# Rework of the one-column path of the reciprocal square root helper used in the closing normalisation

A Trainium2 kernel in Tile, reviewed for correctness before it was run.

## The reference

~~~python
import math
import jax, jax.numpy as jnp
from jax import lax
import numpy as np
D_MODEL = 1024
BATCH = 1
SEQ = 512
DEPTH = 1
HEAD_DIM = 64
SB_HEADS = 8
SW_HEADS = 8
SW_KV_HEADS = 2
SW_GROUP = SW_HEADS // SW_KV_HEADS
WINDOW = 128
BLOCK = 128
D_FF = 4 * D_MODEL
PLE_DIM = 256
N_BUCKETS = 32
MAX_DISTANCE = 128
EPS = 1e-6
SB_W = SB_HEADS * HEAD_DIM
SW_QW = SW_HEADS * HEAD_DIM
SW_KVW = SW_KV_HEADS * HEAD_DIM
IN_COLS = 3 * SB_W + SW_QW + 2 * SW_KVW + 2 * D_MODEL
kernel_name = "stick_breaking_swa_sink_hybrid_block"
def rmsnorm(x, g):
    xf = x.astype(jnp.float32)
    r = lax.rsqrt(jnp.mean(xf * xf, axis=-1, keepdims=True) + EPS)
    return (xf * r).astype(x.dtype) * g
def t5_causal_bucket(dist):
    max_exact = N_BUCKETS // 2
    d = jnp.maximum(dist, 0)
    df = jnp.maximum(d, 1).astype(jnp.float32)
    large = max_exact + (jnp.log(df / max_exact) / math.log(MAX_DISTANCE / max_exact)
                         * (N_BUCKETS - max_exact)).astype(jnp.int32)
    large = jnp.minimum(large, N_BUCKETS - 1)
    return jnp.where(d < max_exact, d, large)
def stick_breaking_attention(q, k, v):
    b_, s_, h_, dh = q.shape
    nb = s_ // BLOCK
    scale = dh ** -0.5
    qb = q.reshape(b_, nb, BLOCK, h_, dh).transpose(1, 0, 3, 2, 4)
    kpos = jnp.arange(s_)
    def one_block(args):
        qblk, n = args
        z = jnp.einsum('bhqd,bshd->bhqs', qblk, k).astype(jnp.float32) * scale
        qpos = n * BLOCK + jnp.arange(BLOCK)
        causal = kpos[None, :] < qpos[:, None]
        log_beta = jax.nn.log_sigmoid(z)
        log_1mb = jnp.where(causal, jax.nn.log_sigmoid(-z), 0.0)
        suffix = lax.cumsum(log_1mb, axis=3, reverse=True) - log_1mb
        a = jnp.where(causal, jnp.exp(log_beta + suffix), 0.0)
        return jnp.einsum('bhqs,bshd->bqhd', a.astype(v.dtype), v)
    o = lax.map(one_block, (qb, jnp.arange(nb)))
    return o.transpose(1, 0, 2, 3, 4).reshape(b_, s_, h_ * dh)
def sliding_window_sink_attention(q, k, v, sinks, bias):
    b_, s_ = q.shape[:2]
    nb = s_ // BLOCK
    scale = HEAD_DIM ** -0.5
    qb = q.reshape(b_, nb, BLOCK, SW_KV_HEADS, SW_GROUP, HEAD_DIM)
    pad = jnp.zeros((b_, BLOCK, SW_KV_HEADS, HEAD_DIM), k.dtype)
    kp = jnp.concatenate([pad, k], axis=1).reshape(b_, nb + 1, BLOCK, SW_KV_HEADS, HEAD_DIM)
    vp = jnp.concatenate([pad, v], axis=1).reshape(b_, nb + 1, BLOCK, SW_KV_HEADS, HEAD_DIM)
    kb = jnp.concatenate([kp[:, :-1], kp[:, 1:]], axis=2)
    vb = jnp.concatenate([vp[:, :-1], vp[:, 1:]], axis=2)
    s = jnp.einsum('bnqkgd,bnskd->bnkgqs', qb, kb).astype(jnp.float32) * scale + bias
    i = jnp.arange(BLOCK)[:, None]
    j = jnp.arange(2 * BLOCK)[None, :]
    dist = BLOCK + i - j
    band = (dist >= 0) & (dist < WINDOW)
    key_abs = (jnp.arange(nb)[:, None, None] - 1) * BLOCK + j[None]
    valid = band[None] & (key_abs >= 0)
    s = jnp.where(valid[None, :, None, None], s, -jnp.inf)
    sink = sinks.astype(jnp.float32).reshape(SW_KV_HEADS, SW_GROUP)[None, None, :, :, None, None]
    m = jnp.maximum(jnp.max(s, axis=-1, keepdims=True), sink)
    e = jnp.exp(s - m)
    denom = jnp.sum(e, axis=-1, keepdims=True) + jnp.exp(sink - m)
    pr = (e / denom).astype(v.dtype)
    o = jnp.einsum('bnkgqs,bnskd->bnqkgd', pr, vb)
    return o.reshape(b_, s_, SW_HEADS * HEAD_DIM)
def window_bias(rel_bias):
    i = jnp.arange(BLOCK)[:, None]
    j = jnp.arange(2 * BLOCK)[None, :]
    dist = BLOCK + i - j
    bias = rel_bias[t5_causal_bucket(dist)]
    return bias.transpose(2, 0, 1).reshape(SW_KV_HEADS, SW_GROUP, BLOCK, 2 * BLOCK)
def setup_inputs(seed: int = 0) -> dict:
    key = jax.random.key(seed)
    ks = jax.random.split(key, 20)
    f32 = jnp.float32
    def nrm(k, shape, fan_in):
        return jax.random.normal(k, shape, f32) * (fan_in ** -0.5)
    return {
        "x": jax.random.normal(ks[0], (BATCH, SEQ, D_MODEL), f32),
        "p": jax.random.normal(ks[1], (DEPTH, BATCH, SEQ, PLE_DIM), f32),
        "w_in": nrm(ks[2], (DEPTH, D_MODEL, IN_COLS), D_MODEL),
        "w_up_a": nrm(ks[3], (DEPTH, SB_W, D_MODEL), SB_W),
        "w_up_b": nrm(ks[4], (DEPTH, SW_QW, D_MODEL), SW_QW),
        "w_o": nrm(ks[5], (DEPTH, D_MODEL, D_MODEL), D_MODEL),
        "w_ff1": nrm(ks[6], (DEPTH, D_MODEL, D_FF), D_MODEL),
        "w_ff2": nrm(ks[7], (DEPTH, D_FF, D_MODEL), D_FF),
        "w_pe": nrm(ks[8], (DEPTH, PLE_DIM, D_MODEL), PLE_DIM),
        "w_pg": nrm(ks[9], (DEPTH, D_MODEL, D_MODEL), D_MODEL),
        "g_mix": 1.0 + 0.01 * jax.random.normal(ks[10], (DEPTH, D_MODEL), f32),
        "g_mlp": 1.0 + 0.01 * jax.random.normal(ks[11], (DEPTH, D_MODEL), f32),
        "g_pe": 1.0 + 0.01 * jax.random.normal(ks[12], (DEPTH, D_MODEL), f32),
        "g_final": 1.0 + 0.01 * jax.random.normal(ks[13], (D_MODEL,), f32),
        "sinks": 0.5 * jax.random.normal(ks[14], (DEPTH, SW_HEADS), f32),
        "rel_bias": 0.5 * jax.random.normal(ks[15], (N_BUCKETS, SW_HEADS), f32),
    }
def reference(x, p, w_in, w_up_a, w_up_b, w_o, w_ff1, w_ff2, w_pe, w_pg,
              g_mix, g_mlp, g_pe, g_final, sinks, rel_bias):
    b_, s_, _ = x.shape
    bias = window_bias(rel_bias)
    o1 = SB_W
    o2 = o1 + SB_W
    o3 = o2 + SB_W
    o4 = o3 + SW_QW
    o5 = o4 + SW_KVW
    o6 = o5 + SW_KVW
    o7 = o6 + D_MODEL
    for i in range(DEPTH):
        h = rmsnorm(x, g_mix[i])
        proj = h @ w_in[i]
        q_a = proj[..., :o1].reshape(b_, s_, SB_HEADS, HEAD_DIM)
        k_a = proj[..., o1:o2].reshape(b_, s_, SB_HEADS, HEAD_DIM)
        v_a = proj[..., o2:o3].reshape(b_, s_, SB_HEADS, HEAD_DIM)
        q_b = proj[..., o3:o4].reshape(b_, s_, SW_HEADS, HEAD_DIM)
        k_b = proj[..., o4:o5].reshape(b_, s_, SW_KV_HEADS, HEAD_DIM)
        v_b = proj[..., o5:o6].reshape(b_, s_, SW_KV_HEADS, HEAD_DIM)
        gate_a = proj[..., o6:o7]
        gate_b = proj[..., o7:]
        y_a = stick_breaking_attention(q_a, k_a, v_a) @ w_up_a[i]
        y_b = sliding_window_sink_attention(q_b, k_b, v_b, sinks[i], bias) @ w_up_b[i]
        merged = jax.nn.sigmoid(gate_a) * y_a + jax.nn.sigmoid(gate_b) * y_b
        x = x + merged @ w_o[i]
        h = rmsnorm(x, g_mlp[i])
        x = x + jnp.square(jax.nn.relu(h @ w_ff1[i])) @ w_ff2[i]
        pe = p[i] @ w_pe[i]
        x = x + pe * jax.nn.sigmoid(rmsnorm(x, g_pe[i]) @ w_pg[i])
    return rmsnorm(x, g_final)
_first_inputs = setup_inputs
def setup_inputs(seed=0):
    import zlib
    import numpy as np
    out = dict(_first_inputs(seed))
    spreads = {}
    factors = {}
    for name, (base, spread) in spreads.items():
        noise = np.random.default_rng([zlib.crc32(name.encode()), seed]).standard_normal(out[name].shape)
        drawn = base * np.exp(spread * noise) if base else spread * noise
        out[name] = __import__('jax').numpy.asarray(drawn.astype(out[name].dtype))
    for name, factor in factors.items():
        out[name] = (out[name] * factor).astype(out[name].dtype)
    return out
_narrow_inputs = setup_inputs
def setup_inputs(seed=0):
    out = dict(_narrow_inputs(seed))
    wider = {'g_mix': 12.0, 'g_mlp': 7.61, 'g_pe': 12.0, 'g_final': 6.2, 'sinks': 12.0}
    for name, times in wider.items():
        mean = out[name].mean()
        out[name] = (mean + times * (out[name] - mean)).astype(out[name].dtype)
    return out
_drawn_inputs = setup_inputs
def setup_inputs(seed=0):
    import zlib
    import numpy as np
    out = dict(_drawn_inputs(seed))
    spreads = {}
    factors = {'g_pe': 3.916}
    for name, (base, spread) in spreads.items():
        noise = np.random.default_rng([zlib.crc32(name.encode()), seed]).standard_normal(out[name].shape)
        drawn = base * np.exp(spread * noise) if base else spread * noise
        out[name] = __import__('jax').numpy.asarray(drawn.astype(out[name].dtype))
    for name, factor in factors.items():
        out[name] = (out[name] * factor).astype(out[name].dtype)
    return out
~~~

## The kernel before

This version passed the check below.

~~~python
import math
from contextlib import ExitStack
import numpy as np
import concourse.bass as bass
import concourse.tile as tile
from concourse import mybir
from concourse.masks import make_identity
from concourse._compat import with_exitstack
F32 = mybir.dt.float32
F32R = mybir.dt.float32r
I32 = mybir.dt.int32
AF = mybir.ActivationFunctionType
ALU = mybir.AluOpType
P = 128
S = 512
D = 1024
HD = 64
DFF = 4096
PLE = 256
NT = S // P
KD = D // P
U = 1024
EPS = 1e-6
NEG = -1.0e30
QS = HD ** -0.5
N_BUCKETS = 32
MAX_DISTANCE = 128
WARM = 8
QA, KA, VA, QB, KB, VB, GA, GB = 0, 512, 1024, 1536, 2048, 2176, 2304, 3328
SB_OFF = {3: 0, 2: 512, 0: 896, 1: 1024}
SB_W = 1280
@with_exitstack
def trunk(ctx, tc, xT_in, x_in, pT_in, w_in, w_up_a, w_up_b, w_o, w_ff1, w_ff2, w_pe, w_pg, g_final, pack, scratch, out):
    nc = tc.nc
    cpool = ctx.enter_context(tc.tile_pool(name="cpool", bufs=1))
    wpool = ctx.enter_context(tc.tile_pool(name="wpool", bufs=1))
    hpool = ctx.enter_context(tc.tile_pool(name="hpool", bufs=1))
    bpool = ctx.enter_context(tc.tile_pool(name="bpool", bufs=2))
    tpool = ctx.enter_context(tc.tile_pool(name="tpool", bufs=4))
    mixing = ExitStack()
    spool = mixing.enter_context(tc.tile_pool(name="spool", bufs=1))
    apool = mixing.enter_context(tc.tile_pool(name="apool", bufs=4))
    pspool = ctx.enter_context(tc.tile_pool(name="pspool", bufs=1, space=bass.MemoryType.PSUM))
    slots = {"h": 16, "x": 8, "a": 8, "qk": 12, "w": 12, "t": 4}
    banks = {"p": 3, "z": 2, "at": 2, "o": 1}
    def f32(ap):
        return ap.bitcast(F32)
    def slot(name, tag, dt=F32):
        return (hpool if tag in "hx" else spool).tile([P, S], dt, tag=tag, name=name, bufs=slots[tag])
    def pair(name, tag):
        return slot(name + "h", tag, F32R), slot(name + "l", tag, F32R)
    def big(name, i, dt=F32R):
        return bpool.tile([P, 2048], dt, tag=f"big{i}", name=name, bufs=2)
    def small(name, n):
        return tpool.tile([P, n], F32, tag=f"t{n}", name=name)
    def bank(name, tag="p"):
        return pspool.tile([P, S], F32, tag=tag, name=name, bufs=banks[tag])
    def split(hi, lo, src, g=None):
        if g is None:
            nc.scalar.copy(hi, src)
            nc.vector.tensor_tensor(lo, src, f32(hi), op=ALU.subtract)
        else:
            nc.scalar.activation(hi, src, AF.Copy, scale=g)
            nc.vector.scalar_tensor_tensor(lo, src, g, f32(hi), op0=ALU.mult, op1=ALU.subtract)
    count = [0]
    def unit(src, n, dest=None):
        count[0] += 1
        i = count[0]
        raw = wpool.tile([P, U], F32, tag="raw", name=f"wr{i}", bufs=4)
        nc.sync.dma_start(raw, src)
        hi, lo = dest or [wpool.tile([P, U], F32R, tag=f"w{e}", name=f"w{e}{i}", bufs=3) for e in ("hi", "lo")]
        split(hi, lo, raw)
        return [b.rearrange("p (k c) -> p k c", c=n) for b in (hi, lo)]
    def mm3(ps, ahi, alo, bhi, blo, start, stop, more=False):
        nc.tensor.matmul(ps, ahi, bhi, start=start, stop=False, skip_group_check=more)
        nc.tensor.matmul(ps, ahi, blo, start=False, stop=False, skip_group_check=more)
        nc.tensor.matmul(ps, alo, bhi, start=False, stop=stop, skip_group_check=more)
    def columns(ps, w, acts, c=0, start=True, stop=True):
        whi, wlo = w
        n = len(acts)
        for k, (hi, lo) in enumerate(acts):
            mm3(ps, whi[:, k, c:c + P], wlo[:, k, c:c + P], hi, lo, start and k == 0, stop and k == n - 1)
    def rsqrt(name, v, n):
        y = small(name + "y", n)
        t = small(name + "t", n)
        w = small(name + "w", n)
        ts, tt = nc.vector.tensor_scalar, nc.vector.tensor_tensor
        def residue():
            if n == 1:
                nc.vector.scalar_tensor_tensor(w, y, v, y, op0=ALU.mult, op1=ALU.mult)
            else:
                tt(w, y, y, op=ALU.mult)
                tt(w, w, v, op=ALU.mult)
        ts(y.bitcast(I32), v.bitcast(I32), -0.5, 0x5F1FFFF9, op0=ALU.mult, op1=ALU.add)
        residue()
        ts(t, w, -0.703952253, 0.703952253 * 2.38924456, op0=ALU.mult, op1=ALU.add)
        tt(y, y, t, op=ALU.mult)
        residue()
        ts(t, w, 0.375, -1.25, op0=ALU.mult, op1=ALU.add)
        if n == 1:
            ts(t, t, w, 1.875, op0=ALU.mult, op1=ALU.add)
        else:
            tt(t, t, w, op=ALU.mult)
            ts(t, t, 1.875, None, op0=ALU.add)
        tt(y, y, t, op=ALU.mult)
        return y
    def rsqrt_mean(name, ss, n):
        v = small(name + "v", n)
        nc.vector.tensor_scalar(v, ss, 1.0 / D, EPS, op0=ALU.mult, op1=ALU.add)
        return rsqrt(name, v, n)
    ident = cpool.tile([P, P], F32, name="ident")
    ones = cpool.tile([P, P], F32, name="ones")
    nc.vector.memset(ones, 1.0)
    warm = small("warm", 1)
    nc.scalar.activation(warm, ones[:, 0:1], AF.Exp)
    wps = bank("warm", "o")
    for i in range(WARM):
        nc.tensor.matmul(wps[:, :P], ones, ones, start=True, stop=True)
    pk = cpool.tile([P, 32], F32, name="pk")
    nc.scalar.dma_start(pk, pack[:, 0:32])
    hot = slot("hot", "w")
    nc.gpsimd.dma_start(hot[:, 0:136], pack[:, 32:168])
    sink = pk[:, 24:32]
    def gcol(i, k):
        return pk[:, 8 * i + k:8 * i + k + 1]
    make_identity(nc, ident)
    def row_bcast(name, r):
        d = slot(name + "d", "t")
        for t in range(NT):
            nc.vector.tensor_scalar(d[:, t * P:(t + 1) * P], ident, r[:, t:t + 1], None, op0=ALU.mult)
        ps = bank(name + "ps", "o")
        nc.tensor.matmul(ps, ones, d, start=True, stop=True)
        rb = spool.tile([P, S], F32, tag="rb", name=name)
        nc.vector.tensor_copy(rb, ps)
        return rb
    def mean_rsqrt(name, accs):
        ps = bank(name + "ss", "o")
        for t in range(NT):
            for i, acc in enumerate(accs):
                nc.tensor.matmul(ps[:, 2 * t:2 * t + 1], acc[:, t * P:(t + 1) * P], ones[:, 0:1],
                                 start=(i == 0), stop=(i == len(accs) - 1))
        return rsqrt_mean(name, ps.rearrange("p (a b) -> p a b", b=2)[:, 0:4, 0], 4)
    xk = [slot(f"xk{k}", "x") for k in range(KD)]
    h1 = [pair(f"h1_{k}", "h") for k in range(KD)]
    with tc.manual_schedule(engines={mybir.EngineType.Activation, mybir.EngineType.DVE}):
        kv = [[wpool.tile([P, U], dt, tag=tag, name=f"kv{tag}{i}", bufs=n) for tag, dt, n in
               (("raw", F32, 4), ("whi", F32R, 3), ("wlo", F32R, 3))] for i in range(2)]
        def some(i, h):
            raw, hi, lo = [b[:, h * S:(h + 1) * S] for b in kv[i]]
            nc.sync.dma_start(raw, w_in[i][:, h * S:(h + 1) * S])
            split(hi, lo, raw)
        some(0, 0)
        for k in range(KD):
            nc.sync.dma_start(xk[k], xT_in[k * P:(k + 1) * P, :])
            split(*h1[k], xk[k], gcol(0, k))
            if k in (0, 2, 3):
                some(*{0: (1, 0), 2: (0, 1), 3: (1, 1)}[k])
        wk, wv = [[b.rearrange("p (k c) -> p k c", c=P) for b in t[1:]] for t in kv]
        wq0 = unit(w_in[2], P)
        sq = []
        for k in range(KD):
            sq.append(slot(f"s1sq{k}", "w"))
            nc.scalar.activation(sq[k], xk[k], AF.Square)
            if k % 4:
                e = nc.gpsimd if k < 4 else nc.vector
                e.tensor_tensor(sq[k // 4 * 4], sq[k // 4 * 4], sq[k], op=ALU.add)
        wq1 = unit(w_in[3], P)
        r1 = cpool.tile([P, 4], F32, name="r1")
        nc.vector.tensor_copy(r1, mean_rsqrt("r1", [sq[0], sq[4]]))
        rb = row_bcast("rb1", r1)
    kps = bank("kb")
    columns(kps, wk, h1)
    vps = bank("vb")
    columns(vps, wv, h1)
    qps = []
    for i in range(4):
        qps.append(bank(f"qb{i}", ("p", "z", "z", "at")[i]))
        columns(qps[i], (wq0, wq1)[i] if i < 2 else unit(w_in[2 + i], P), h1)
    bps = bank("bps", "o")
    nc.tensor.matmul(bps[:8, :P], hot[:N_BUCKETS, 128:136], hot[:N_BUCKETS, 0:P], start=True, stop=True)
    cvec = slot("cvec", "w")[:8]
    nc.gpsimd.memset(cvec, NEG)
    nc.vector.tensor_copy(cvec[:, P - 1:2 * P - 1], bps[:8, :P])
    nc.gpsimd.dma_start(scratch, cvec)
    hank = []
    for i in range(4):
        h = slot(f"hank{i}", "a").rearrange("p (a b) -> p a b", a=2)
        nc.gpsimd.dma_start(h, bass.AP(scratch.tensor, scratch.offset + 2 * i * S, [[1, P], [S, 2], [1, 256]]))
        hank.append(h)
    def scaled(t, ps, row):
        nc.vector.tensor_tensor(t, ps, row, op=ALU.mult)
        return t
    def q_stack(name, ps, tag):
        t = scaled(slot(name + "t", "t"), ps, rb)
        e = slot(name + "e", tag, F32R)
        o = slot(name + "o", tag, F32R)
        nc.scalar.mul(e[0:64], t[0:64], QS)
        nc.scalar.mul(o[64:128], t[64:128], QS)
        nc.vector.scalar_tensor_tensor(e[64:128], t[0:64], QS, f32(e[0:64]), op0=ALU.mult, op1=ALU.subtract)
        nc.vector.scalar_tensor_tensor(o[0:64], t[64:128], QS, f32(o[64:128]), op0=ALU.mult, op1=ALU.subtract)
        return e, o
    def k_dup(name, ps, tag):
        t = scaled(slot(name + "t", "t"), ps, rb)
        e = slot(name + "e", tag, F32R)
        o = slot(name + "o", tag, F32R)
        nc.scalar.copy(e[0:64], t[0:64])
        nc.scalar.copy(o[64:128], t[64:128])
        nc.scalar.copy(e[64:128], t[0:64])
        nc.scalar.copy(o[0:64], t[64:128])
        return t, e, o
    t, kbe, kbo = k_dup("kb", kps, "a")
    kle = slot("kble", "a", F32R)
    klo = slot("kblo", "a", F32R)
    for a, b in ((0, 64), (64, 128)):
        nc.vector.tensor_tensor(kle[a:b], t[0:64], f32(kbe[0:64]), op=ALU.subtract)
        nc.vector.tensor_tensor(klo[a:b], t[64:128], f32(kbo[64:128]), op=ALU.subtract)
    kb_hi, kb_lo = (kbe, kbo), (kle, klo)
    t = scaled(slot("vbt", "t"), vps, rb)
    ps = bank("vbT", "o")
    for i in range(NT):
        nc.tensor.transpose(ps[:, i * P:(i + 1) * P], t[:, i * P:(i + 1) * P], ident)
    ps = ps.rearrange("p (s c) -> p s c", s=NT)
    vb = cpool.tile([P, NT, 2, 2, HD], F32R, tag="vb", name="vb")
    for kv in range(2):
        src = ps[:, :, kv * HD:(kv + 1) * HD]
        split(vb[:, :, kv, kv, :], vb[:, :, kv, 1 - kv, :], src)
    qb = []
    for i in range(4):
        qb += q_stack(f"qb{i}", qps[i], "x")
    va2 = [big(f"va{i}", 0).rearrange("p (s a b c d) -> p s a b c d", s=2, a=4, b=2, c=2) for i in range(2)]
    va = [va2[t // 2][:, t % 2] for t in range(NT)]
    ob_hi = big("ob_hi", 1)
    ob_lo = big("ob_lo", 1)
    def sliding(n):
        nk = 256 if n else 128
        per = S // nk
        k0 = (n - 1) * P if n else 0
        m = small(f"m{n}", 8)
        acc = small(f"acc{n}", 8)
        e_of = {}
        for kv in range(2):
            s = apool.tile([P, SB_W], F32, tag="sb", name=f"s{n}_{kv}")
            for h0 in range(4 * kv, 4 * kv + 4, per):
                ps = bank(f"z{n}_{h0}", "z")
                for h in range(h0, h0 + per):
                    c = (h - h0) * nk
                    lhs = qb[h][:, n * P:(n + 1) * P]
                    nc.tensor.matmul(ps[:, c:c + nk], lhs, kb_hi[kv][:, k0:k0 + nk], start=True, stop=False)
                    nc.tensor.matmul(ps[:, c:c + nk], lhs, kb_lo[kv][:, k0:k0 + nk], start=False, stop=True)
                for h in range(h0, h0 + per):
                    c = (h - h0) * nk
                    e_of[h] = s[:, (h % 4) * nk:(h % 4 + 1) * nk]
                    nc.vector.tensor_tensor_reduce(
                        e_of[h], ps[:, c:c + nk], hank[h // 2][:, h % 2, nk - 1::-1], 1.0, sink[:, h:h + 1],
                        ALU.add, ALU.max, accum_out=m[:, h:h + 1])
        neg = small(f"neg{n}", 8)
        nc.vector.tensor_scalar(neg, m, -1.0, None, op0=ALU.mult)
        es = small(f"es{n}", 8)
        nc.vector.tensor_tensor(es, sink, neg, op=ALU.add)
        nc.scalar.activation(es, es, AF.Exp)
        for h in range(8):
            nc.scalar.activation(e_of[h], e_of[h], AF.Exp, bias=neg[:, h:h + 1], accum_out=acc[:, h:h + 1])
        nc.vector.tensor_tensor(acc, acc, es, op=ALU.add)
        rd = small(f"rd{n}", 8)
        nc.vector.reciprocal(rd, acc)
        for h in range(8):
            nc.scalar.mul(e_of[h], e_of[h], rd[:, h:h + 1])
        ob32 = slot(f"ob32_{n}", "w")
        for kv in range(2):
            po = bank(f"o{n}_{kv}", "o")
            nb = nk // P
            for b in range(nb):
                pt = bank(f"pt{n}_{kv}_{b}", "at")
                for g in range(4):
                    nc.tensor.transpose(pt[:, g * P:(g + 1) * P], e_of[kv * 4 + g][:, b * P:(b + 1) * P], ident)
                hi, lo = pair(f"pT{n}_{kv}_{b}", "w")
                split(hi, lo, pt)
                lhs = vb[:, n - nb + 1 + b, kv, :, :]
                nc.tensor.matmul(po, lhs, hi, start=(b == 0), stop=False)
                nc.tensor.matmul(po, lhs, lo, start=False, stop=(b == nb - 1))
            a, o = kv * HD, (1 - kv) * HD
            tmp = slot(f"otmp{n}_{kv}", "w")
            nc.scalar.copy(tmp[a:a + HD], po[o:o + HD])
            nc.vector.tensor_tensor(ob32[a:a + HD], po[a:a + HD], tmp[a:a + HD], op=ALU.add)
        v = ob32.rearrange("p (g t) -> p g t", g=4)
        dst = [b.rearrange("p (g t) -> p g t", g=4)[:, :, n * P:(n + 1) * P] for b in (ob_hi, ob_lo)]
        split(*dst, v)
    ob = [(ob_hi[:, g * S:(g + 1) * S], ob_lo[:, g * S:(g + 1) * S]) for g in range(4)]
    def values():
        for c in range(2):
            w = [unit(w_in[6 + 2 * c + i], 256) for i in range(2)]
            ps = [bank(f"va{c}{i}") for i in range(2)]
            for t in range(NT):
                cols = slice(t * P, (t + 1) * P)
                dst = ps[t // 2][:, t % 2 * 256:(t % 2 + 1) * 256]
                for k in range(KD):
                    whi, wlo = [b[:, k % 4, :] for b in w[k // 4]]
                    hi, lo = h1[k]
                    mm3(dst, hi[:, cols], lo[:, cols], whi, wlo, k == 0, k == KD - 1)
            for t in range(NT):
                src = ps[t // 2][:, t % 2 * 256:(t % 2 + 1) * 256].rearrange("p (a b d) -> p a b d", a=2, b=2)
                dst = va[t][:, 2 * c:2 * c + 2]
                for par in range(2):
                    split(dst[:, :, par, par, :], dst[:, :, par, 1 - par, :], src[:, :, par, :], r1[:, t:t + 1])
    qk = {}
    def project(pr):
        ps = bank(f"qa{pr}")
        columns(ps, unit(w_in[10 + 2 * pr], P), h1)
        q2 = q_stack(f"qa{pr}", ps, "qk")
        ps = bank(f"ka{pr}")
        columns(ps, unit(w_in[11 + 2 * pr], P), h1)
        t, *k2 = k_dup(f"ka{pr}", ps, "qk")
        kl = [slot(f"ka{pr}l{par}", "qk", F32R) for par in range(2)]
        for par in range(2):
            a = par * HD
            for b in (0, HD):
                nc.vector.tensor_tensor(kl[par][b:b + HD], t[a:a + HD], f32(k2[par][a:a + HD]), op=ALU.subtract)
        qk[pr] = (q2, k2, kl)
    oa = []
    def breaking(pr):
        q2, k2, kl = qk[pr]
        o32 = slot(f"oa32_{pr}", "w")
        for par in range(2):
            h = 2 * pr + par
            a, o = par * HD, (1 - par) * HD
            q, k, kb = q2[par], k2[par], kl[par]
            beta = apool.tile([P, SB_W], F32, tag="sb", name=f"beta{h}")
            keep = apool.tile([P, SB_W], F32, tag="sb", name=f"keep{h}")
            for tiles in ((3,), (2, 0), (1,)):
                ps = bank(f"sz{h}_{tiles[0]}", "z")
                c = 0
                for i in tiles:
                    w = P * (i + 1)
                    cols = slice(i * P, (i + 1) * P)
                    nc.tensor.matmul(ps[:, c:c + w], q[:, cols], k[:, :w], start=True, stop=False)
                    nc.tensor.matmul(ps[:, c:c + w], q[:, cols], kb[:, :w], start=False, stop=True)
                    c += w
                c0 = SB_OFF[tiles[0]]
                nc.scalar.activation(keep[:, c0:c0 + c], ps[:, :c], AF.Sigmoid, scale=-1.0)
                nc.scalar.activation(beta[:, c0:c0 + c], ps[:, :c], AF.Sigmoid)
            for tl, fill in ((keep, 1.0), (beta, 0.0)):
                three = bass.AP(tl.tensor, tl[:, 384:512].offset, [list(tl.ap[0]), [384, 3], [1, P]])
                nc.gpsimd.affine_select(out=three, in_=three, pattern=[[0, 3], [-1, P]], compare_op=ALU.is_gt,
                                        fill=fill, base=0, channel_multiplier=1)
                one = tl[:, 896:1024]
                nc.gpsimd.affine_select(out=one, in_=one, pattern=[[-1, P]], compare_op=ALU.is_gt,
                                        fill=fill, base=0, channel_multiplier=1)
            for i in range(NT):
                c0, w = SB_OFF[i], P * (i + 1)
                rev = keep[:, c0:c0 + w][:, ::-1]
                nc.vector.tensor_tensor_scan(rev, rev, rev, 1.0, op0=ALU.mult, op1=ALU.min)
            nc.vector.tensor_tensor(beta[:, :SB_W - 1], beta[:, :SB_W - 1], keep[:, 1:], op=ALU.mult)
            po = bank(f"so{h}", "o")
            at = {}
            for group in ((0,), (1, 3), (2,)):
                pt = bank(f"at{h}_{group[0]}", "at")
                hi, lo = pair(f"aT{h}_{group[0]}", "w")
                c = 0
                for j in group:
                    at[j] = (hi, lo, c)
                    for i in range(j, NT):
                        c0 = SB_OFF[i] + j * P
                        nc.tensor.transpose(pt[:, c:c + P], beta[:, c0:c0 + P], ident)
                        c += P
                split(hi[:, :c], lo[:, :c], pt[:, :c])
            for j in range(NT):
                hi, lo, c = at[j]
                w = S - j * P
                lhs = va[j][:, pr, par, :, :]
                nc.tensor.matmul(po[:, j * P:], lhs, hi[:, c:c + w], start=(j == 0), stop=False)
                nc.tensor.matmul(po[:, j * P:], lhs, lo[:, c:c + w], start=False, stop=(j == NT - 1))
            tmp = slot(f"satmp{h}", "w")
            nc.scalar.copy(tmp[a:a + HD], po[o:o + HD])
            nc.vector.tensor_tensor(o32[a:a + HD], po[a:a + HD], tmp[a:a + HD], op=ALU.add)
        o2 = pair(f"oa{pr}", "a")
        split(*o2, o32)
        oa.append(o2)
    gate = {}
    def gates(name, i):
        for m in (2 * i, 2 * i + 1):
            ps = bank(f"{name}g{m}")
            columns(ps, unit(w_in[(18 if name == "a" else 26) + m], P), h1)
            g = scaled(slot(f"{name}t{m}", "x" if name == "b" else "t" if m < 4 else "qk"), ps, rb)
            nc.scalar.activation(g, g, AF.Sigmoid)
            gate[name, m] = g
    def outputs(name, i):
        w = unit((w_up_a if name == "a" else w_up_b)[i], 256)
        for j in range(2):
            m = 2 * i + j
            g = gate[name, m]
            ps = bank(f"{name}y{m}", "z" if name == "a" and m in (3, 4) else "p")
            columns(ps, w, oa if name == "a" else ob, j * P)
            nc.vector.tensor_tensor(g, g, ps, op=ALU.mult)
    sliding(0)
    sliding(1)
    sliding(2)
    values()
    project(0)
    sliding(3)
    breaking(0)
    for pr in range(1, 4):
        project(pr)
        breaking(pr)
    for i in range(4):
        gates("b", i)
    for i in range(4):
        outputs("b", i)
    for i in range(4):
        gates("a", i)
    merged = []
    mg = []
    for i in range(4):
        if i % 2 == 0:
            mg.append([big(f"mg{i}{e}", i // 2) for e in range(2)])
        outputs("a", i)
        for j in range(2):
            m = 2 * i + j
            g = gate["a", m]
            nc.vector.tensor_tensor(g, g, gate["b", m], op=ALU.add)
            merged.append([b[:, (m % 4) * S:(m % 4 + 1) * S] for b in mg[-1]])
            split(*merged[m], g)
    mixing.close()
    fpool = ctx.enter_context(tc.tile_pool(name="fpool", bufs=1))
    def plain(name):
        return fpool.tile([P, U], F32, tag="raw", name=name, bufs=8)
    def factor(name):
        return [fpool.tile([P, U], F32R, tag=f"m{e}", name=f"m{e}{name}", bufs=2) for e in ("hi", "lo")]
    def half(name, tag, n, dt=F32):
        return fpool.tile([P, S], dt, tag=tag, name=name, bufs=n)
    pT = plain("pT").rearrange("p (k c) -> p k c", k=2)
    for k in range(2):
        nc.sync.dma_start(pT[:, k], pT_in[k * P:(k + 1) * P, :])
    phl = [[half(f"pT{k}{e}", "pe1", 4, F32R) for e in ("h", "l")] for k in range(2)]
    for k in range(2):
        split(*phl[k], pT[:, k])
    pe = [[None] * 2 for t in range(NT)]
    def embed(j, tags):
        whi, wlo = unit(w_pe[j], S)
        yield
        ps = [bank(f"pe{j}_{t}", tags[t]) for t in range(NT)]
        for t in range(NT):
            cols = slice(t * P, (t + 1) * P)
            for k in range(2):
                hi, lo = phl[k]
                mm3(ps[t], hi[:, cols], lo[:, cols], whi[:, k, :], wlo[:, k, :], k == 0, k == 1)
        yield
        for t in range(NT):
            pe[t][j] = half(f"pe{t}{j}", f"pe{j}", 4)
            nc.scalar.copy(pe[t][j], ps[t])
        yield
    x2 = [[slot(f"x2_{t}{j}", "x") for j in range(2)] for t in range(NT)]
    def turned(name, dst, i, k, tag):
        ps = bank(f"{name}p{k}", tag)
        for t in range(NT):
            nc.tensor.transpose(ps[:, t * P:(t + 1) * P], x2[t][k // 4][:, k % 4 * P:(k % 4 + 1) * P], ident)
        split(*dst[k], ps, gcol(i, k))
    def squares(name, ss, j, t):
        nc.scalar.activation(half(f"{name}{j}{t}", "e", 3), x2[t][j], AF.Square, accum_out=ss[j][:, t:t + 1])
    h2 = [pair(f"h2_{k}", "h") for k in range(KD)]
    ss = [small(f"ss2_{j}", 4) for j in range(2)]
    for j in range(2):
        for t in range(NT):
            nc.sync.dma_start(x2[t][j], x_in[t * P:(t + 1) * P, j * S:(j + 1) * S])
        ps = [bank(f"wo{j}_{t}", (("p", "p", "p", "z"), ("at", "at", "o", "z"))[j][t]) for t in range(NT)]
        for c in range(4):
            whi, wlo = unit(w_o[4 * j + c], S)
            for k in range(2):
                hi, lo = merged[2 * c + k]
                for t in range(NT):
                    cols = slice(t * P, (t + 1) * P)
                    mm3(ps[t], hi[:, cols], lo[:, cols], whi[:, k], wlo[:, k], c == 0 and k == 0, c == 3 and k == 1)
            if j == 1 and c == 1:
                for k in range(4):
                    turned("h2", h2, 1, k, ("p", "p", "p", "z")[k])
        for t in range(NT):
            nc.vector.tensor_tensor(x2[t][j], x2[t][j], ps[t], op=ALU.add)
            squares("junk", ss, j, t)
    for _ in embed(0, ("p", "p", "p", "z")):
        pass
    for k in range(4, KD):
        turned("h2", h2, 1, k, ("at", "at", "o", "z")[k - 4])
    nc.vector.tensor_tensor(ss[0], ss[0], ss[1], op=ALU.add)
    nc.vector.tensor_scalar(ss[0], ss[0], 1.0 / D, EPS, op0=ALU.mult, op1=ALU.add)
    rr = [cpool.tile([P, 4], F32, name=f"rr{j}") for j in range(2)]
    nc.vector.reciprocal(rr[0], ss[0])
    nc.vector.tensor_scalar(rr[1], rr[0], -1.0, None, op0=ALU.mult)
    tt = nc.vector.tensor_tensor
    def products(q, ua, ub):
        a11, a21 = [ua[:, :, i * 256:(i + 1) * 256] for i in range(2)]
        a12, a22 = [ub[:, :, i * 256:(i + 1) * 256] for i in range(2)]
        def load(name, kh, jh):
            t = [plain(f"{name}_{q}{c}") for c in range(2)]
            for c in range(2):
                nc.sync.dma_start(t[c], w_ff2[((q * 2 + kh) * 2 + jh) * 2 + c])
            return t
        def more(t, kh, jh):
            for c in range(2):
                nc.gpsimd.dma_start(t[c], w_ff2[((q * 2 + kh) * 2 + jh) * 2 + c], accum_op=ALU.add)
        def area(name, tag):
            return [bank(f"{name}{q}_{i}", tag) for i in range(2)]
        def product(name, a, b, ps, start=False, g=None, then=None):
            m = [x.rearrange("p (k c) -> p k c", k=4) for x in factor(f"{name}{q}")]
            w = []
            if not callable(a):
                split(*m, a, g)
            for c in range(2):
                count[0] += 1
                pool, n = ((wpool, 3), (fpool, 2))[c]
                w.append([pool.tile([P, U], F32R, tag=f"w{e}", name=f"w{e}{count[0]}", bufs=n) for e in ("hi", "lo")])
                split(*w[c], b[c])
            if callable(a):
                split(*m, a(), g)
            for c in range(2):
                whi, wlo = [x.rearrange("p (k c) -> p k c", k=2) for x in w[c]]
                for k in range(2):
                    for i in range(2):
                        cols = slice(i * P, (i + 1) * P)
                        mm3(ps[i], m[0][:, 2 * c + k, cols], m[1][:, 2 * c + k, cols], whi[:, k], wlo[:, k],
                            start and c == 0 and k == 0, c == 1 and k == 1, not start)
                if c == 0 and then:
                    then()
        def onto(ps, i, j):
            for t in range(2):
                nc.vector.scalar_tensor_tensor(x2[2 * i + t][j], ps[t], rr[j][:, 2 * i + t:2 * i + t + 1],
                                               x2[2 * i + t][j], op0=ALU.mult, op1=ALU.add)
        def mix(name, x, y):
            s = fpool.tile([P, U], F32, tag="s", name=f"{name}_{q}", bufs=2).rearrange("p (k c) -> p k c", k=4)
            tt(s, x, y, op=ALU.subtract)
            return s
        b11, tx = load("b11", 0, 0), load("tx", 0, 1)
        more(tx, 1, 1)
        yield
        pc, pb = area("pc", "at"), area("pb", "z")
        product("p1", a11, b11, pc, True)
        yield
        product("p7", mix("s3", a11, a21), tx, pb, True)
        onto(pc, 0, 0)
        more(tx, 0, 0)
        ty = tx
        if q == 3:
            more(tx, 1, 0)
            ty = load("ty", 0, 1)
            more(ty, 1, 1)
            more(ty, 0, 0)
        t1, b21, b22 = load("t1", 0, 1), load("b21", 1, 0), load("b22", 1, 1)
        more(t1, 0, 0)
        yield
        ss = []
        def sums():
            ss.append(mix("s1", a21, a22))
            ss.append(mix("s2", ss[0], a11))
            return ss[1]
        product("p6", sums, ty, pc)
        s1, s2 = ss
        onto(pb, 1, 1)
        if q < 3:
            more(tx, 1, 0)
        yield
        product("p4", a22, tx, pb)
        onto(pc, 1, 0)
        yield
        product("p5", s1, t1, pc, g=-1.0)
        onto(pb, 1, 0)
        yield
        pa = area("pa", "z")
        product("p2", a12, b21, pa, True)
        onto(pc, 1, 1)
        yield
        nc.vector.scalar_tensor_tensor(s2, a12, -1.0, s2, op0=ALU.mult, op1=ALU.subtract)
        def rest():
            onto(pa, 0, 0)
            if q == 3:
                first()
        product("p3", s2, b22, pc, then=rest)
        onto(pc, 0, 1)
        yield
    h3 = [pair(f"h3_{k}", "h") for k in range(KD)]
    wg = []
    def first():
        for k in range(4):
            if k % 2 == 0:
                wg.append(unit(w_pg[k // 2], S))
            turned("h3", h3, 2, k, ("p", "p", "p", "o")[k])
    last = None
    for q in range(4):
        uu = [big(f"u{q}{i}", i, F32).rearrange("p (k c) -> p k c", k=4) for i in range(2)]
        this = products(q, *uu)
        for m in range(8):
            ps = bank(f"f{q}_{m}")
            columns(ps, unit(w_ff1[8 * q + m], P), h2)
            u = uu[m // 4][:, m % 4]
            nc.scalar.activation(u, ps, AF.Relu)
            tt(u, u, ps, op=ALU.mult)
            if last and m < 5:
                next(last)
            if m in (3, 5, 6):
                next(this)
        last = this
    gf = cpool.tile([P, D], F32, tag="vb", name="gf")
    nc.sync.dma_start(gf, bass.AP(g_final.tensor, g_final.offset, [[0, P], [1, D]]))
    with tc.manual_schedule(engines={mybir.EngineType.Activation, mybir.EngineType.DVE, mybir.EngineType.PE}):
        emb = embed(1, ("o", "p", "p", "p"))
        for step in (emb, emb, last, emb, last, last, last, last):
            next(step)
        ps = [bank(f"pg0_{t}", ("z", "z", "p", "p")[t]) for t in range(NT)]
        def quarter(c):
            whi, wlo = wg[c]
            for k in range(2):
                hi, lo = h3[2 * c + k]
                for t in range(NT):
                    cols = slice(t * P, (t + 1) * P)
                    mm3(ps[t], hi[:, cols], lo[:, cols], whi[:, k], wlo[:, k], c == 0 and k == 0, c == 3 and k == 1)
        quarter(0)
        for k in range(4, KD):
            turned("h3", h3, 2, k, ("p", "o", "at", "at")[k - 4])
            if k % 2:
                wg.append(unit(w_pg[k // 2], S))
        for c in range(1, 4):
            quarter(c)
        ss = [small(f"ss3_{j}", 4) for j in range(2)]
        for j in range(2):
            for t in range(NT):
                squares("junc", ss, j, t)
        nc.vector.tensor_tensor(ss[0], ss[0], ss[1], op=ALU.add)
        r3 = rsqrt_mean("r3", ss[0], 4)
        wl = [big(f"wpg{i}", i // 2) for i in range(4)]
        wlast = [unit(w_pg[4 + c], S, [wl[2 * (c // 2) + e][:, c % 2 * U:(c % 2 + 1) * U] for e in range(2)]) for c in range(4)]
        sums = [small(f"ssd{t}", 3) for t in range(NT)]
        def injected(t, ps, c0, n, part):
            j, c = divmod(c0, S)
            g = half(f"pgs{t}_{part}", "e", 3)[:, :n]
            nc.scalar.activation(g, ps, AF.Sigmoid, scale=r3[:, t:t + 1])
            nc.vector.tensor_tensor(g, g, pe[t][j][:, c:c + n], op=ALU.mult)
            dst = x2[t][j][:, c:c + n]
            nc.vector.tensor_tensor(dst, dst, g, op=ALU.add)
            if t == NT - 1:
                nc.vector.tensor_tensor_reduce(g, dst, dst, 1.0 / D, sums[t][:, part - 1:part] if part else EPS,
                                               ALU.mult, ALU.add, accum_out=sums[t][:, part:part + 1])
            return g, dst
        def squared(t, part, g, dst):
            nc.scalar.activation(g, dst, AF.Square, accum_out=sums[t][:, part:part + 1])
        def scaled_gf(t):
            nc.vector.tensor_tensor(x2[t][0], x2[t][0], gf[:, :S], op=ALU.mult)
        done = []
        for t in range(NT):
            done.append(injected(t, ps[t], 0, S, 0))
            if t:
                squared(t - 1, 0, *done[t - 1])
        scaled_gf(NT - 1)
        def mean(t):
            v = small(f"v4_{t}", 1)
            nc.vector.tensor_scalar(v, sums[t][:, 0:1], 1.0 / D, EPS, op0=ALU.mult, op1=ALU.add)
            nc.vector.tensor_scalar(v, sums[t][:, 1:2], 1.0 / D, v, op0=ALU.mult, op1=ALU.add)
            return v
        def scaled_half(t, j, r4):
            dst = x2[t][j]
            if j == 0:
                nc.scalar.mul(dst, dst, r4[:, 0:1])
            else:
                nc.vector.scalar_tensor_tensor(dst, dst, r4[:, 0:1], gf[:, S:], op0=ALU.mult, op1=ALU.mult)
            (nc.sync if j else nc.scalar).dma_start(out[t * P:(t + 1) * P, j * S:(j + 1) * S], dst)
        def gate(t, i, n, tag):
            w = S // n
            ps = bank(f"pg1_{t}{i}", tag)
            for k in range(KD):
                hi, lo = h3[k]
                whi, wlo = [b[:, k % 2, i * w:(i + 1) * w] for b in wlast[k // 2]]
                mm3(ps[:, :w], hi[:, t * P:(t + 1) * P], lo[:, t * P:(t + 1) * P], whi, wlo, k == 0, k == KD - 1)
            return injected(t, ps[:, :w], S + i * w, w, 1 + i)
        for t in range(NT - 1):
            squared(t, 1, *gate(t, 0, 1, ("at", "at", "p")[t]))
            scaled_gf(t)
            if t < NT - 2:
                r4 = rsqrt(f"r4_{t}", mean(t), 1)
                for j in range(2):
                    scaled_half(t, j, r4)
        t = NT - 1
        gate(t, 0, 2, "p")
        r4 = rsqrt(f"r4_{t - 1}", mean(t - 1), 1)
        scaled_half(t - 1, 0, r4)
        gate(t, 1, 2, "z")
        r5 = rsqrt(f"r4_{t}", sums[t][:, 2:3], 1)
        scaled_half(t, 0, r5)
        scaled_half(t, 1, r5)
        scaled_half(t - 1, 1, r4)
def _bucket_onehot():
    d = np.arange(P)
    exact = N_BUCKETS // 2
    df = np.maximum(d, 1).astype(np.float32)
    large = exact + (
        np.log(df / np.float32(exact)) / np.float32(math.log(MAX_DISTANCE / exact)) * np.float32(N_BUCKETS - exact)
    ).astype(np.int32)
    bucket = np.where(d < exact, d, np.minimum(large, N_BUCKETS - 1))
    hot = np.zeros((N_BUCKETS, P), np.float32)
    hot[bucket, d] = 1.0
    return hot
def _units(w, col0, ncols, k0=0, nk=None):
    nk = nk or w.shape[0] // P - k0
    a = w[k0 * P:(k0 + nk) * P, col0:col0 + ncols]
    return a.reshape(nk, P, ncols).transpose(1, 0, 2).reshape(P, nk * ncols)
def _layout(x, p, w_in, w_up_a, w_up_b, w_o, w_ff1, w_ff2, w_pe, w_pg, g_mix, g_mlp, g_pe, g_final, sinks, rel_bias):
    pack = np.zeros((P, 168), np.float32)
    for i, g in enumerate((g_mix, g_mlp, g_pe)):
        pack[:, 8 * i:8 * i + 8] = g.reshape(KD, P).T
    pack[:, 24:32] = sinks.reshape(1, 8)
    pack[:N_BUCKETS, 32:160] = _bucket_onehot()
    pack[:N_BUCKETS, 160:168] = rel_bias
    w_in, w_up_a, w_up_b, w_o, w_ff1, w_ff2, w_pe, w_pg = [
        w.reshape(w.shape[-2:]) for w in (w_in, w_up_a, w_up_b, w_o, w_ff1, w_ff2, w_pe, w_pg)]
    ins = [(KB, P), (VB, P)] + [(QB + P * i, P) for i in range(4)]
    win = [_units(w_in, c, n) for c, n in ins]
    win += [_units(w_in, VA + 256 * c, 256, 4 * i, 4) for c in range(2) for i in range(2)]
    win += [_units(w_in, c + P * i, P) for i in range(4) for c in (QA, KA)]
    win += [_units(w_in, c + P * i, P) for c in (GA, GB) for i in range(KD)]
    heads = w_up_b.reshape(2, 4, HD, D).transpose(1, 0, 2, 3).reshape(4 * P, D)
    return {
        "xT": x.reshape(S, D).T,
        "x": x.reshape(S, D),
        "pT": p.reshape(S, PLE).T,
        "w_in": np.stack(win),
        "w_up_a": np.stack([_units(w_up_a, 256 * i, 256) for i in range(4)]),
        "w_up_b": np.stack([_units(heads, 256 * i, 256) for i in range(4)]),
        "w_o": np.stack([_units(w_o, S * j, S, 2 * c, 2) for j in range(2) for c in range(4)]),
        "w_ff1": np.stack([_units(w_ff1, P * m, P) for m in range(DFF // P)]),
        "w_ff2": np.stack([_units(w_ff2, S * j, S, 8 * q + 4 * k + 2 * c, 2)
                           for q in range(4) for k in range(2) for j in range(2) for c in range(2)]),
        "w_pe": np.stack([_units(w_pe, S * j, S) for j in range(2)]),
        "w_pg": np.stack([_units(w_pg, S * j, S, 2 * c, 2) for j in range(2) for c in range(4)]),
        "g_final": g_final.reshape(D),
        "pack": pack,
    }
def kernel(**inputs):
    import concourse.bacc as _bacc
    import concourse.tile as _tile
    from concourse.bass_utils import run_bass_kernel_spmd as _run
    nc = _bacc.Bacc("TRN2", target_bir_lowering=False, num_devices=1, dynamic_dma_scratch_size=2048)
    arrays, args = {}, []
    for name, a in _layout(**{k: np.asarray(v) for k, v in inputs.items()}).items():
        arrays[f"in_{name}"] = np.ascontiguousarray(a)
        args.append(nc.dram_tensor(f"in_{name}", a.shape, F32, kind="ExternalInput").ap())
    args.append(nc.dram_tensor("bias_line", (8, S), F32, kind="Internal").ap())
    args.append(nc.dram_tensor("out", (S, D), F32, kind="ExternalOutput").ap())
    with _tile.TileContext(nc, schedule_with_timeline_sim=True) as tc:
        trunk(tc, *args)
    r = _run(nc, [arrays], core_ids=[0])
    return np.asarray(r.results[0]["out"]).reshape(1, S, D)
~~~

## The change

The final RMS norm needs a per-token reciprocal square root on a single column, and that chain of tiny VectorE operations sits on the kernel's tail. The change shortens the `n == 1` path. It no longer forms the refined estimate and then recomputes its residue from `v`; it gets the second residue straight from the first correction factor as `t * w * t`, and applies both factors in one closing `scalar_tensor_tensor`. The four-column path keeps its arithmetic.

~~~diff
--- before.py
+++ after.py
@@ -84,25 +84,29 @@
         y = small(name + "y", n)
         t = small(name + "t", n)
         w = small(name + "w", n)
         ts, tt = nc.vector.tensor_scalar, nc.vector.tensor_tensor
+        ts(y.bitcast(I32), v.bitcast(I32), -0.5, 0x5F1FFFF9, op0=ALU.mult, op1=ALU.add)
+        if n == 1:
+            stt = nc.vector.scalar_tensor_tensor
+            stt(w, y, v, y, op0=ALU.mult, op1=ALU.mult)
+            ts(t, w, -0.703952253, 0.703952253 * 2.38924456, op0=ALU.mult, op1=ALU.add)
+            stt(w, t, w, t, op0=ALU.mult, op1=ALU.mult)
+            z = small(name + "z", n)
+            ts(z, w, 0.375, -1.25, op0=ALU.mult, op1=ALU.add)
+            ts(z, z, w, 1.875, op0=ALU.mult, op1=ALU.add)
+            stt(y, y, t, z, op0=ALU.mult, op1=ALU.mult)
+            return y
         def residue():
-            if n == 1:
-                nc.vector.scalar_tensor_tensor(w, y, v, y, op0=ALU.mult, op1=ALU.mult)
-            else:
-                tt(w, y, y, op=ALU.mult)
-                tt(w, w, v, op=ALU.mult)
-        ts(y.bitcast(I32), v.bitcast(I32), -0.5, 0x5F1FFFF9, op0=ALU.mult, op1=ALU.add)
+            tt(w, y, y, op=ALU.mult)
+            tt(w, w, v, op=ALU.mult)
         residue()
         ts(t, w, -0.703952253, 0.703952253 * 2.38924456, op0=ALU.mult, op1=ALU.add)
         tt(y, y, t, op=ALU.mult)
         residue()
         ts(t, w, 0.375, -1.25, op0=ALU.mult, op1=ALU.add)
-        if n == 1:
-            ts(t, t, w, 1.875, op0=ALU.mult, op1=ALU.add)
-        else:
-            tt(t, t, w, op=ALU.mult)
-            ts(t, t, 1.875, None, op0=ALU.add)
+        tt(t, t, w, op=ALU.mult)
+        ts(t, t, 1.875, None, op0=ALU.add)
         tt(y, y, t, op=ALU.mult)
         return y
     def rsqrt_mean(name, ss, n):
         v = small(name + "v", n)
~~~

## The check

The check is the build for the chip, then a run in the instruction-level simulator with its race detector on. The run must end, and the outputs must be finite and agree with the reference within bounds. The ways it can end:

A. it passes
B. a data race: two accesses to the same memory (SBUF, PSUM or DRAM) that nothing orders, a PSUM bank conflict among them
C. a semaphore race: a wait that different increments can meet, or an increment or clear that is not ordered with a wait and can change what the wait sees
D. deadlock or hang: instructions wait on each other for ever, whether the build finds the cycle, the simulator stops, or the run times out
E. NaN or inf turns up in an output or on the way
F. wrong values: finite, but they differ from the reference by more than the check allows
G. a read of memory that was never written or still holds another tile's data, or an access out of bounds
H. the build refuses the kernel: no space, an operand or instruction that the hardware rules do not allow, or a check of the builder such as low-precision accumulation
I. the chip stops the program with an error

## The review, before the run

**Arithmetic.** The old path forms y1 = y0·t, then w1 = y1·v·y1, then y1·(0.375·w1² − 1.25·w1 + 1.875). The new path takes w0 = y0·v·y0 and w1 = (t·w0)·t, which is the same number because y1²·v = t²·w0. It ends with `stt(y, y, t, z, ...)` = (y0·t)·z. Only rounding differs, at a few ulp. The seed line with `0x5F1FFFF9` is unchanged, so wrong values are unlikely.

**Operands.** `stt(w, t, w, t, ...)` writes the tile that is also its pointer scalar. The earlier, passing kernel has the same aliasing in `mean`, where `v` is both output and scalar. All operands are fp32 `[P, 1]` SBUF tiles starting at partition 0. Every tile is written before it is read.

**The `n == 4` path.** `residue()` and the tail are the old `else` branches and the order is unchanged. The callers `r1` and `r3` are unaffected.

**Ordering, PSUM, DMA.** No bank, DMA or hand-written semaphore is touched. All new work is on VectorE over tracked tiles, so dependencies are generated.

**Slots of tag `t1`.** This place deserves the least trust. `small` allocates with `tag=f"t{n}"` from `tpool`, which has `bufs=4`. The one-column helper used to take three tiles (y, w, t); `z = small(name + "z", n)` makes four. At the first write of `z`, three others are still needed:
- `w` is read by that write and again by `ts(z, z, w, 1.875, ...)`.
- `t` is read by the closing `stt`.
- `y` is read by the closing `stt` and afterwards by the callers.

So one call needs all four slots at that moment, and no other `t1` tile may be alive.

Call by call:
- `r4_0`: the mean tile `v4_0` is last read by `stt(w, y, v, y, ...)`, before `z` is written. Live are y, w, t, plus z, which makes 4. It fits.
- `r4_1`: both `scaled_half(0, ...)` calls precede it, so `r4_0y` can be released. It fits.
- `r4_2`: the `r4_1` readers precede it and `v4_2` is released early. It fits.
- `r4_3`, the `r5` call: `v` is `sums[t][:, 2:3]`, which has tag `t3`, so no `t1` slot comes back from it. `r4_2y` is still alive, because `scaled_half(t - 1, 1, r4)` is the last line of the block, after `r5` and both of its `scaled_half` calls. Live when `ts(z, w, 0.375, -1.25, ...)` wants its slot: `r4_2y`, `r4_3y`, `r4_3w`, `r4_3t`. That is 4 of 4, and z is the fifth.

In the old code the same moment held `r4_2y` plus y, w and t, exactly 4. The pool had no spare slot.

**Can any of the four be released first?** `r4_3w`, `r4_3t` and `r4_3y` all have readers at or after the write of `z`. `r4_2y` is released only after the VectorE `scalar_tensor_tensor` in `scaled_half(t - 1, 1, r4)`.

That instruction is independent of `r5`, and a free scheduler could hoist it. But the whole tail is inside `tc.manual_schedule(engines={Activation, DVE, PE})`, which by its name and use keeps VectorE in written order. `z` then waits for a release that depends on a later VectorE instruction, and that instruction sits behind `z`'s write. This is a cycle over slots, which the build should report. It is not a lack of SBUF space: the tiles are one column wide and only the tag's count is short.

**Other tags.** `t3` holds four `ssd` tiles in 4 slots, unchanged. The `t4` and `t8` users are unchanged.

**Residual doubt.** The kernel passes only if the manual schedule still lets the last `scaled_half` move ahead of the `r5` chain.

Chances: A 6%, B 1%, C 0.5%, D 89%, E 0.5%, F 1%, G 1%, H 0.8%, I 0.2%.

Forecast: D

## The result

The version deadlocked.

~~~text
DeadlockException: Deadlock detected!
Tile r4_3z_6162 (needed by I-6163, InstTensorScalarPtr from kernel.py::95) is waiting for a slot of tag 't1' of pool 'tpool' (bufs=4); all of that tag's slots are held by r4_2y_6112, r4_3t_6156, r4_3w_6157, r4_3y_6155.
If the tiles on a line above must be live at the same time, raise bufs= for their tag or give some of them another tag.
  line 747, in kernel: with _tile.TileContext(nc, schedule_with_timeline_sim=True) as tc:
~~~

## The repair

A later version passed the same check. Against the failing version:

~~~diff
--- before.py
+++ after.py
@@ -52,7 +52,7 @@
     def big(name, i, dt=F32R):
         return bpool.tile([P, 2048], dt, tag=f"big{i}", name=name, bufs=2)
     def small(name, n):
-        return tpool.tile([P, n], F32, tag=f"t{n}", name=name)
+        return tpool.tile([P, n], F32, tag=f"t{n}", name=name, bufs=16 if n == 1 else 4)
     def bank(name, tag="p"):
         return pspool.tile([P, S], F32, tag=tag, name=name, bufs=banks[tag])
     def split(hi, lo, src, g=None):
~~~

## Why

**The fault.** The new `n == 1` path of `rsqrt` allocates a fourth one-column tile, `z = small(name + "z", n)`. In the failing version `small` is `tpool.tile([P, n], F32, tag=f"t{n}", name=name)`, and `tpool` is opened with `bufs=4`. Every one-column tile of that pool therefore shares the four slots of tag `t1`.

**What is alive inside one call.** A tile takes its slot at its first write. For `z` that is `ts(z, w, 0.375, -1.25, op0=ALU.mult, op1=ALU.add)`. Counting from the hunk's start at line 84 puts this statement on line 95, the line in the message. Three tiles of the same call are still needed there:
- `w`, read by this instruction and by `ts(z, z, w, 1.875, ...)`;
- `t`, read by the closing `stt(y, y, t, z, ...)`;
- `y`, read by that same instruction and then by the callers.

With `z` the call needs all four slots, so no other `t1` tile may be alive.

**The call that breaks it.** The end of the block reads, in code order:
1. `r4 = rsqrt(f"r4_{t - 1}", mean(t - 1), 1)`. Here `t` is 3, so the result is `r4_2y`.
2. `scaled_half(t - 1, 0, r4)`, on ScalarE.
3. `gate(t, 1, 2, "z")`.
4. `r5 = rsqrt(f"r4_{t}", sums[t][:, 2:3], 1)`. This creates `r4_3y`, `r4_3t`, `r4_3w` and `r4_3z`.
5. `scaled_half(t, 0, r5)` and `scaled_half(t, 1, r5)`.
6. `scaled_half(t - 1, 1, r4)`, a VectorE instruction and the last reader of `r4_2y`.

The waiter, the first write of `r4_3z`, lies in step 4. The last reader that would free `r4_2y` lies in step 6. The readers that would free the other three slots come at or after the waiting write.

So `r4_3z` waits for a slot held by `r4_2y`, while step 6 stands behind that write on VectorE in written order. The message names exactly these four holders. The old path stopped at `r4_2y` plus y, t and w, which filled the tag with nothing to spare.

The earlier one-column calls fit in four slots, because the previous results have their last readers before the next call. The mean tile is last read by `stt(w, y, v, y, ...)`, before `z` is written.

**The repair.** The single changed line gives `small` the argument `bufs=16 if n == 1 else 4`. Tag `t1` then has a fifth slot for `z`. This cures the fault: the five tiles really are alive together, and each now has its own memory. The passing version differs from the failing one in nothing else, so the new arithmetic, the aliasing in `stt(w, t, w, t, ...)` and the `n == 4` path had no part in the failure. The `else 4` keeps the other widths at the pool's value.

By the count above, five slots would be enough (not run). Moving `scaled_half(t - 1, 1, r4)` ahead of `r5` should also free the slot in time (not run).

**Not settled.** No run shows the same code outside `tc.manual_schedule`. That step 6 could not be moved ahead of the wait is read from the written order and from `r4_2y` standing among the holders. Whether fewer than sixteen slots would cost time is not shown.

## On a chip

The build stops while it assigns slots, so there is no program for a chip to run. If the same order were emitted with four slots and a wait for the free one, VectorE would hang. The Trainium skill page "PSUM — Partial Sum Buffer" states that its queue is strictly first in, first out, so the later instruction that frees the slot could not pass the waiting one; this is an inference (not run).

## The review in hindsight

The review was right, and the deciding step was to count the live `t1` tiles separately for each call instead of once for the helper. For the last call it wrote "That is 4 of 4, and z is the fifth", and its list of holders is the one the tool printed. It also found the reader that keeps `r4_2y` alive, `scaled_half(t - 1, 1, r4)`, after the whole `r5` chain.

Asking "Can any of the four be released first?" turned a full tag into a cycle: three holders are read by the waiting chain itself, and the fourth is freed only by a later VectorE instruction.

One link rested on inference: that the manual schedule keeps written order "by its name and use". The review said so and kept it as its residual doubt. The reported deadlock agrees with that reading.

## What to carry to other kernels

When a change adds a temporary to a helper that is called many times, count the live tiles of its tag at the temporary's first write, call by call, including results of earlier calls whose readers come later. A tag whose slots are all held by live tiles at that moment has no room for one more. Where every holder's last reader comes at or after the waiting write on the same engine, and that engine is kept in written order, expect a deadlock at build time, and give the tag at least as many slots as tiles that must be alive together.
